# A change to a kernel

A Trainium2 kernel in raw Bass. Each change is traced through the code before it is run; then its result is given, and at the end why.

## The inputs

From the reference program:

~~~python
D_MODEL = 1024
BATCH = 1
SEQ = 1024
DEPTH = 1
CHUNK = 64
CONV_CH = D_MODEL // 2
CONV_WIDTH = 31
RET_HEADS = 8
RET_DV = (D_MODEL // 2) // RET_HEADS
RET_DK = RET_DV // 2
D_MIX = CONV_CH + RET_HEADS * RET_DV
N_MEM = 256
XATTN_HEADS = 4
XATTN_HEAD_DIM = D_MODEL // XATTN_HEADS
D_FF = 4 * D_MODEL
ROPE_BASE = 10000.0
EPS = 1e-6
IN_SPLITS = (CONV_CH, CONV_CH, RET_HEADS * RET_DK, RET_HEADS * RET_DK, RET_HEADS * RET_DV, RET_HEADS * RET_DV)
D_IN = sum(IN_SPLITS)
GRID_W = 64
CTX_LEN = 256
N_HEADS = 8
N_KV_HEADS = 2
HEAD_DIM = 64
GQA_GROUP = N_HEADS // N_KV_HEADS
ATT_WIDTH = N_HEADS * HEAD_DIM
KV_WIDTH = N_KV_HEADS * HEAD_DIM
CONV_WIDTH_2 = D_MODEL - ATT_WIDTH
CONV_GROUPS = 8
CONV_K = 3
WINDOW = 128
BLOCK = 128
ROPE_THETA = 10000.0
N_EXPERTS = 16
EC_CAPACITY_FACTOR = 2
D_EXPERT = 1024
IN_WIDTH = ATT_WIDTH + 2 * KV_WIDTH + 3 * CONV_WIDTH_2
_drawn_inputs = setup_inputs
def setup_inputs(seed=0):
    out = dict(first_inputs(seed))
    for name, value in second_inputs(seed + 1).items():
        if name != "x":
            out[name + "_2"] = value
    return out
def setup_inputs(seed=0):
    import zlib
    import numpy as np
    out = dict(_drawn_inputs(seed))
    spreads = {}
    factors = {'norm_mix_w': 2.868,
     'conv_b': 3.204,
     'conv_ln_w': 5.297,
     'conv_ln_b': 6.616,
     'ret_gn_w': 6.232,
     'norm_xattn_w': 8.0,
     'norm_mem_w': 8.0,
     'norm_mlp_w': 3.073,
     'ctx_2': 3.867,
     'b_ada_2': 4.615,
     'sink_2': 8.0,
     'g_ffn_2': 3.066}
    for name, (base, spread) in spreads.items():
        noise = np.random.default_rng([zlib.crc32(name.encode()), seed]).standard_normal(out[name].shape)
        drawn = base * np.exp(spread * noise) if base else spread * noise
        out[name] = __import__('jax').numpy.asarray(drawn.astype(out[name].dtype))
    for name, factor in factors.items():
        out[name] = (out[name] * factor).astype(out[name].dtype)
    return out
~~~

## The kernel

This version passes the check below. Parts that the changes do not touch are left out, as marked.

~~~python
from contextlib import ExitStack
import numpy as np
import concourse.bass as bass
from concourse import mybir
from concourse.alu_op_type import AluOpType as ALU
ACT = mybir.ActivationFunctionType
F32 = mybir.dt.float32
F32R = mybir.dt.float32r
BF16 = mybir.dt.bfloat16
I32 = mybir.dt.int32
U32 = mybir.dt.uint32
AX = mybir.AxisListType.X
P = 128
S = 1024
D = 1024
NT = S // P
KT = D // P
CC = 512
TAPS = 31
HALF_TAPS = 10
CONV_OPS = 4 * TAPS + 2 * HALF_TAPS
# ... lines 22 to 30 left out
NE, CAP = 16, 128
# ... lines 32 to 34 left out
CI = 0
CO = CI + P
CF = CO + P
CM = CF + 16
CC2 = CM + 2 * P
CSEL = CC2 + 2 * NT * 32
CPERS = CSEL + 8
# ... lines 42 to 56 left out
    tok = np.arange(S)
# ... lines 58 to 77 left out
def build(nc, x, mem, positions, norm_mix_w, w_in, conv_w, conv_b, conv_ln_w, conv_ln_b, ret_gn_w, w_out,
# ... lines 79 to 86 left out
    K = 1024
    O_RAW, O_WH, O_WL = BASE, BASE + 16 * K, BASE + 32 * K
    O_AH, O_AL = BASE + 48 * K, BASE + 80 * K
    O_R = BASE + 112 * K
    O_S = O_R + 80 * K + 512
    O_T = O_S + 7 * K + 256
    def at(name, shape, dt, off):
        return nc.alloc_sbuf_tensor_at(name, shape, dt, offset=off)
# ... lines 95 to 97 left out
    AH = at("act_hi", [P, 8, S], F32R, O_AH)
    AL = at("act_lo", [P, 8, S], F32R, O_AL)
    X = at("x_tokens", [P, NT, D], F32, O_R + 48 * K + 512)
# ... lines 101 to 104 left out
    CST = at("consts_sb", [P, CPERS], F32, o); o += CPERS * 4
    SS = at("sum_squares", [P, 64], F32, o); o += 256
    SD = at("root_mean_square", [P, 64], F32, o); o += 256
    RS = at("rms_scale", [P, 64], F32, o); o += 256
# ... lines 109 to 115 stand in the diff
    assert o <= O_T, (o, O_T)
    IDN = CST[:, CI:CI + P]
    ONESM = CST[:, CO:CO + P]
    COS2 = CST[:, CC2:CC2 + NT * 32].rearrange("p (t f) -> p t f", t=NT)
    SIN2 = CST[:, CC2 + NT * 32:CC2 + 2 * NT * 32].rearrange("p (t f) -> p t f", t=NT)
    U = at("conv_in", [P, 4, S + PADT], F32, O_R)
    YC = at("conv_out", [P, 4, S], F32, O_R + 16 * K + 512)
# ... lines 123 to 125 left out
    SQ = at("conv_squares", [P, 4, S], F32, O_R)
    CH = at("conv_hi", [P, 4, S], F32R, O_R + 16 * K + 512)
# ... lines 128 to 177 left out
    GF = at("gain_row_final", [P, D], F32, O_T + 4 * K)
# ... lines 179 to 195 left out
    assert o <= O_S
    P2 = at("w_probs", [P, 2, 640], F32, O_T)
    OTN = at("w_out_T", [P, 512], F32, O_T + 5 * K)
    PT4 = at("w_probs_T", [P, 2, 5, 4, P], F32, O_R + 8 * K)
    GT1 = at("gate_row1", [P, D], F32, O_R)
# ... lines 201 to 216 stand in the diff
    EW = [at(f"expert_w{i}", [P, 4, D], F32, O_WH + 16 * K * i) for i in range(6)]
    XS = at("expert_rows", [P, D], F32, O_R + 24 * K)
    XTH = at("expert_rows_T_hi", [P, 8, P], F32R, O_R + 28 * K)
    XTL = at("expert_rows_T_lo", [P, 8, P], F32R, O_T)
    EWH = [at(f"expert_w_hi{i}", [P, 4, D], F32R, a) for i, a in enumerate((O_RAW, O_R + 32 * K + 512, O_R + 64 * K + 512, O_R + 4 * K))]
    EWL = [at(f"expert_w_lo{i}", [P, 4, D], F32R, O_WH + 16 * K * i) for i in range(4)]
# ... lines 223 to 231 left out
    BK = [PAIR[i // 2][:, 512 * (i % 2):512 * (i % 2 + 1)] for i in range(8)]
    with ExitStack() as stack:
        def sem(name):
            return stack.enter_context(nc.semaphore(name))
        w_raw = [sem("w_raw0"), sem("w_raw1")]
        w_hi, w_ready, w_used = sem("w_hi_made"), sem("w_ready"), sem("w_used")
# ... lines 238 to 240 left out
        cst_in, x_in, vec_in, gain_in = sem("cst_in"), [sem(f"x_and_expert_w_in{t}") for t in range(NT)], sem("vec_in"), sem("gain_in")
        dve_link, act_link, pool_link = sem("dve_link"), sem("act_link"), sem("pool_link")
        links = {"dve": 0, "act": 0, "pool": 0}
        def dlink(ins):
            links["dve"] += 1
            ins.then_inc(dve_link, 1)
            nc.vector.wait_ge(dve_link, links["dve"])
# ... lines 248 to 305 left out
        def sp_load(b, half, src, width=512, when=None):
# ... lines 307 to 336 left out
        def tok(t):
            return slice(t * P, (t + 1) * P)
        def gemm_tokens(b, n0, lo=0, hi=NT, before=None, after=None, lhs=None, rhs_cols=(0, 512), lhs_k=None):
# ... lines 340 to 358 left out
        def gemm_features(b, n0, before=None, after=None, off=0):
# ... lines 360 to 401 left out
        def norm_hi(i, dst):
            for hb in range(2):
                q = 2 * i + hb
                nc.scalar.wait_ge(nm_tp, q + 1)
                nc.scalar.activation(dst[:, 4 * hb:4 * hb + 4, :], BK[4 + q % 4][:, :].rearrange("p (c n) -> p c n", c=4),
                                     ACT.Copy).then_inc(nm_hi, 1)
        def norm_lo(i, hi, dst):
            for hb in range(2):
                q = 2 * i + hb
                nc.vector.wait_ge(nm_hi, q + 1)
                nc.vector.tensor_tensor(dst[:, 4 * hb:4 * hb + 4, :],
                                        BK[4 + q % 4][:, :].rearrange("p (c n) -> p c n", c=4),
                                        hi[:, 4 * hb:4 * hb + 4, :], ALU.subtract).then_inc(nm_lo, 1)
# ... lines 415 to 447 left out
        def residual_dve(b, n0, ni, gain_count, loaded=None):
            for half in range(2):
                if half == 1:
                    nc.vector.wait_ge(gain_in, gain_count)
                for t in range(NT):
# ... lines 453 to 459 left out
                    nc.vector.tensor_tensor(xs, xs, acc(n), ALU.add).then_inc(acc_dve, 1)
# ... lines 461 to 470 left out
        ADA_COLS = 6 * D // 512
        ADA_BOTH = 2
# ... lines 473 to 483 stand in the diff
            sem(s) for s in ("ret_y_gated", "ret_sq", "ret_var", "ret_sd", "ret_yn", "ret_ty", "ret_hi", "ret_lo"))
        ret_gg, ret_in = sem("ret_gate_gained"), sem("ret_consts_in")
        ln_mean, ln_d, ln_sq, ln_var, ln_sd, ln_rstd, ln_yn, ln_silu, ln_hi, ln_lo = (
            sem("ln_" + s) for s in ("mean", "d", "sq", "var", "sd", "rstd", "yn", "silu", "hi", "lo"))
        x2_in = [sem(f"x_again{t}") for t in range(NT)]
        rows_in = sem("mem_and_ctx_rows_in")
        xa_s, xa_m, xa_e, xa_p, xa_t, xa_pt, xa_o, xa_hi, xa_lo = (
            sem("xa_" + s) for s in ("scores", "max", "exp", "probs", "probs_T", "copied", "out", "hi", "lo"))
        u_sq, u_hi, u_lo = sem("hidden_squared"), sem("hidden_hi_made"), sem("hidden_lo_made")
        mod_in, gain_made = sem("mod_rows_in"), sem("gain_made")
# ... lines 494 to 509 stand in the diff
        W_SPLIT = 4 * (B_W2 + 2)
        ex_xt, ex_xc, ex_g, ex_sg, ex_u, ex_he, ex_ht, ex_hc, ex_d, ex_y, ex_gv = (
            sem("ex_" + s) for s in ("rows_T", "rows_copied", "gate", "silu", "up", "hidden", "hidden_T", "hidden_copied",
# ... lines 513 to 518 left out
        def _(sp):
            sp.dma_start(GAIN[:, :], norm_mix_w.partition_broadcast(P)).then_inc(cst_in, 16)
            for t in range(NT):
                sp.dma_start(X[:, t, :], x[0, tok(t), :]).then_inc(x_in[t], 16)
                if t == 0:
                    sp.dma_start(CST[:, :], consts).then_inc(cst_in, 16)
# ... lines 525 to 543 left out
            with sp.Fori(0, NFB - 1) as f:
                for half in range(2):
                    sp.wait_ge(w_ready, f * 8 + 4 * B_ML + 2 * (half + 1))
                    sp.dma_start(two_rows(half), down_piece(f, half)).then_inc(w_raw[half], 16)
                for half in range(2):
                    sp.wait_ge(w_ready, f * 8 + 4 * (B_ML + 1) + 2 * (half + 1))
                    sp.dma_start(raw[:, half, :, :], up_piece(f + 1, half)).then_inc(w_raw[half], 16)
            for half in range(2):
                sp.wait_ge(w_ready, 4 * (B_I2 - 2) + 2 * (half + 1))
# ... lines 553 to 560 left out
            def load_expert(e, m, half, when=None):
                slot = 2 * m + half
                if when is not None:
                    sp.wait_ge(frees[slot], when)
# ... lines 565 to 569 left out
                sp.dma_start(EW[slot][:, :, :], src.rearrange("(k p) n -> p k n", p=P)).then_inc(ew_in[slot], 16)
# ... lines 571 to 593 left out
        def _(pool):
            def row(dst, src, s):
                nc.gpsimd.dma_start(dst, src.partition_broadcast(dst.shape[0])).then_inc(s, 16)
# ... lines 597 to 657 left out
            def mod_store(f, i):
                pool.wait_ge(mod_made, 2 * (f - 1) + (i + 1))
                pool.sem_inc(pool_link, 1)
                pool.dma_start(mod_d[:, bass.ds(1024 * (f - 1) + 512 * i, 512)], MODB[:, i, :],
                               accum_op=ALU.add).then_inc(mod_out[i], 16)
# ... lines 663 to 687 left out
            row(GC[:, :], g_mix_2[0], rows_in)
            row(SHC[:, :], mod_d[1, 0:D], rows_in)
# ... lines 690 to 692 left out
            row(RT2[:, :, :].rearrange("p a n -> p (a n)"), mod_d[1, D:2 * D], rows_in)
            pool.wait_ge(x_saved, 16 * NT)
            pool.wait_ge(nm_xn, N_CTX)
            pool.memset(KZ4[64:128, 0:4:2, :], 0.0).then_inc(kz_zero, 1)
            pool.memset(KZ4[0:64, 1:4:2, :], 0.0).then_inc(kz_zero, 1)
            pool.wait_ge(acc_ready, T_KV + 10)
            pool.memset(U2[:, :, 0:S + 2:S + 1], 0.0).then_inc(u2_pad, 1)
# ... lines 700 to 706 stand in the diff
                pool.dma_start(X[:, t, :], xsave_d[tok(t), :]).then_inc(x2_in[t], 16)
            pool.dma_start(WR[:, :, :], w_router_2[0].rearrange("(k p) n -> p k n", p=P)).then_inc(wr_in, 16)
            for t in range(NT):
                pool.wait_ge(x3_new, t + 1)
                pool.dma_start(acc_d[tok(t), :], X[:, t, :]).then_inc(x3_out, 16)
# ... lines 712 to 728 stand in the diff
                    continue
                if e == NE - 1:
                    pool.indirect_dma_start(XZ[:, :], None, acc_d[:, :], bass.IndirectOffsetOnAxis(ap=GI[:, e:e + 1], axis=0)).then_inc(xs_in, 16)
                    continue
                pool.wait_ge(ex_y, e + 2)
                pool.indirect_dma_start(acc_d[:, :], bass.IndirectOffsetOnAxis(ap=GI[:, e:e + 1], axis=0), YE[:, :], None,
                                        compute_op=ALU.add).then_inc(y_out, 16)
                pool.wait_ge(y_out, 16 * e + 16)
                pool.sem_inc(y_free, 1)
            pool.wait_ge(fin_out, 16 * NT)
            pool.wait_ge(pl_x, 8 + NT + 1)
            pool.indirect_dma_start(out[0], bass.IndirectOffsetOnAxis(ap=GI[:, NE - 1:NE], axis=0), XZ[:, :], None).then_inc(y_out, 16)
            pool.wait_ge(y_out, 16 * NE)
        @block.scalar
        def _(act):
# ... lines 744 to 753 left out
            act.wait_ge(c_tp, 1)
            act.activation(CS[:, :, :], BK[2][:, 0:16].rearrange("p (a k) -> p a k", a=2), ACT.Silu).then_inc(c_silu, 1)
# ... lines 756 to 765 left out
            act.wait_ge(trig, 1)
            act.activation(CS1[:, :, :, :], ANK[:, :, :, :], ACT.Sin).then_inc(trig, 1)
# ... lines 768 to 939 left out
            def rot_copy(r):
                act.wait_ge(rt_tp, r + 1)
                ps = BK[4 + r % 4]
                if r < 8:
                    act.activation(QT2[:, :, tok(r)], ps.rearrange("p (c n) -> p c n", c=4), ACT.Copy).then_inc(rt_cp, 1)
                    return
                act.wait_ge(kz_zero, 2)
# ... lines 947 to 950 left out
                act.activation(KZ4[64:128, 1, i_], ps[64:128, P:2 * P], ACT.Copy).then_inc(rt_cp, 1)
# ... lines 952 to 959 left out
            for m in range(8):
                if m == 0:
                    act.wait_ge(u2_pad, 1)
# ... lines 963 to 966 left out
                act.activation(U2[:, c, 1 + h * 512:1 + (h + 1) * 512], acc(T_CG + m), ACT.Copy).then_inc(acc_act, 1)
# ... lines 968 to 970 left out
            for c in range(4):
                act.activation(AH[:, 4 + c, :], C2[:, c, :], ACT.Copy).then_inc(c2_hi, 1)
            act.wait_ge(c2_lo, 4)
            for v in range(64 + 15):
# ... lines 975 to 988 left out
                if v >= 11 and (v - 11) % 8 == 0 and v < 64 + 11:
# ... lines 990 to 993 left out
                    act.activation(RLT[:, :], BK[6 + (t + 1) % 2][:, :], ACT.Copy).then_inc(at_rb, 1)
                if v >= 15 and (v - 15) % 8 == 0 and v < 64 + 15:
                    t = (v - 15) // 8
                    act.wait_ge(at_on, t + 1)
                    act.activation(AH[:, 0:4, tok(t)], OTN[:, :].rearrange("p (c n) -> p c n", c=4), ACT.Copy).then_inc(at_hi, 1)
            split_hi(B_W2 + 1)
            def router_exp(t):
# ... lines 1001 to 1009 stand in the diff
                    act.wait_ge(nm_tp, q + 1)
                    if t >= 2 and hb == 0:
                        act.wait_ge(rt_r, t - 1)
                    act.activation(HTR[:, t % 2, 4 * hb:4 * hb + 4, :], BK[4 + q % 2].rearrange("p (c n) -> p c n", c=4),
                                   ACT.Copy).then_inc(nm_hi, 1)
            for t in range(NT + 4):
                if 1 <= t <= NT:
                    h2_copy(t - 1)
                if t < NT:
                    act.wait_ge(x3_new, t + 1)
                    if t >= 2:
                        act.wait_ge(h2_out[t % 2], 16 * (t // 2))
                    elif t == 0:
                        act.wait_ge(gain_made, 3)
# ... lines 1024 to 1031 stand in the diff
                    act.activation(EWH[slot][:, 2 * j:2 * j + 2, :], EW[slot][:, 2 * j:2 * j + 2, :], ACT.Copy).then_inc(w_hi, 1)
            def expert_rows_hi(e):
                act.wait_ge(ex_xt, e + 1)
                act.activation(XTH[:, :, :], PAIR[3][:, :].rearrange("p (c n) -> p c n", c=8), ACT.Copy).then_inc(ex_xc, 1)
            expert_w_hi(0, 0)
            for n in range(2):
                act.wait_ge(h2_out[n], 16 * (NT // 2))
# ... lines 1039 to 1045 stand in the diff
                act.wait_ge(ex_g, e + 1)
                if not first:
                    act.wait_ge(ex_he, e)
                act.activation(SG[:, :], PAIR[0][:, :], ACT.Silu).then_inc(ex_sg, 1)
# ... lines 1050 to 1056 left out
                act.activation(HTE[:, :, :], PAIR[3][:, :].rearrange("p (c n) -> p c n", c=8), ACT.Copy).then_inc(ex_hc, 1)
# ... lines 1058 to 1064 left out
            act.wait_ge(ex_y, NE + 2)
            plain_stats(8 + NT, XZ[:, :], JB)
        @block.vector
        def _(dve):
            dve.wait_ge(cst_in, 32)
            for t in range(NT):
# ... lines 1071 to 1075 left out
                if t == 5:
                    dve.wait_ge(vec_in, 16 * 9)
                    dve.wait_ge(c_tp, 2)
                    dve.tensor_copy(VT[:, :, :], BK[3][:, 64:212].rearrange("p (c r) -> p c r", c=4)).then_inc(vt_sb, 1)
# ... lines 1080 to 1082 left out
            dve.tensor_copy(MKB[:, :, :], CST[:, CM:CM + 2 * P].rearrange("p (a n) -> p a n", a=2)).then_inc(vt_sb, 1)
            def angles():
# ... lines 1085 to 1106 left out
                dve.tensor_copy(POSF[:, 0:1], POS[:, 0:1]).then_inc(trig, 1)
# ... lines 1108 to 1118 left out
            def conv_tap(c, halves):
                j = taps_done[c][halves[0]]
                lo, n = 512 * halves[0], 512 * len(halves)
# ... lines 1122 to 1293 left out
            def ada_piece(f, i, both, first=False):
# ... lines 1295 to 1300 left out
                for k in (kk, kk + 1):
                    for v in vs:
# ... lines 1303 to 1305 left out
                        else:
                            dve.wait_ge(ada_n, done + (len(vs) * (k - 1) + v + 1))
                            ins = dve.scalar_tensor_tensor(out=sums, in0=w, scalar=CS[:, v, k:k + 1], in1=sums,
# ... lines 1309 to 1411 left out
            for j in range(3):
                for c in range(4):
                    if j == 0:
                        i_ = dve.tensor_scalar(C2[:, c, :], U2[:, c, 0:S], VT[:, c, 34:35], None, ALU.mult)
                    else:
                        dve.wait_ge(c2_n, 4 * (j - 1) + c + 1)
                        i_ = dve.scalar_tensor_tensor(out=C2[:, c, :], in0=U2[:, c, j:j + S], scalar=VT[:, c, 34 + j:35 + j],
                                                      in1=C2[:, c, :], op0=ALU.mult, op1=ALU.add)
                    i_.then_inc(c2_n, 1)
            dve.wait_ge(c2_n, 12)
# ... lines 1422 to 1428 left out
            for c in range(4):
                dve.wait_ge(c2_hi, c + 1)
                dve.tensor_tensor(AL[:, 4 + c, :], C2[:, c, :], AH[:, 4 + c, :], ALU.subtract).then_inc(c2_lo, 1)
            for v in range(64 + 16):
                if 2 <= v <= 65 and v % 2 == 1:
                    probs_copy(v - 2, dve.tensor_copy, dve, at_c)
                if v < 64:
# ... lines 1436 to 1441 left out
                    if h == 7:
                        dve.wait_ge(at_m, v + 1)
                        dve.tensor_tensor(ES2[:, 8 * t:8 * t + 8], NM2[:, 8 * t:8 * t + 8], SINK[:, :], ALU.add).then_inc(at_sx, 1)
                if v >= 9 and (v - 9) % 8 == 0 and v < 64 + 9:
# ... lines 1446 to 1449 left out
                    dlink(dve.reciprocal(ls, ls))
                    if t >= 1:
                        dve.wait_ge(at_rt, t)
                    dve.tensor_copy(RLX[:, :, :, :], ls.rearrange("p (c a) -> p c a", a=2).unsqueeze(3).to_broadcast([P, 4, 2, AD])
# ... lines 1454 to 1458 left out
                    dve.tensor_tensor(OTN[:, :], BK[6 + t % 2][:, :], RLT[:, :], ALU.mult).then_inc(at_on, 1)
                if v >= 16 and (v - 16) % 8 == 0 and v < 64 + 16:
                    t = (v - 16) // 8
# ... lines 1462 to 1467 stand in the diff
            dve.wait_ge(gain_made, 3)
            def router_max(t):
                dve.wait_ge(rt_r, t + 1)
                dlink(dve.tensor_reduce(RST[:, 2, t:t + 1], BK[6 + t % 2][:, 0:NE], AX, ALU.max))
                dve.tensor_scalar(RST[:, 0, t:t + 1], RST[:, 2, t:t + 1], -1.0, None, ALU.mult).then_inc(rt_m, 1)
# ... lines 1473 to 1482 stand in the diff
                            split_lo(B_W2 + 1)
                        n = T_W2 + 8 * half + t
# ... lines 1485 to 1490 left out
                        i_ = dve.tensor_tensor(xs, xs, tmp, ALU.add)
                        if half == 1:
                            i_.then_inc(x3_new, 1)
                        else:
                            dlink(i_)
                    if half == 1:
                        if t < NT:
                            norm_rows(N_EXP + t, X[:, t, :], shift=SHIFT)
# ... lines 1499 to 1519 stand in the diff
                if not first:
                    dve.wait_ge(ex_ht, e)
                dve.tensor_tensor(HE[:, :], SG[:, :], PAIR[1][:, :], ALU.mult).then_inc(ex_he, 1)
            def expert_y(e1):
                dve.wait_ge(ex_y, e1)
                dve.tensor_copy(GVC[:, :], GV[:, bass.ds(e1 - 1, 1)] if not isinstance(e1, int) else GV[:, e1 - 1:e1]).then_inc(ex_gv, 1)
# ... lines 1526 to 1528 left out
                dve.scalar_tensor_tensor(out=YE[:, :], in0=PAIR[2][:, :], scalar=GVC[:, 0:1], in1=GT2[:, :], op0=ALU.mult,
                                         op1=ALU.mult).then_inc(ex_y, 1)
            def expert_w_lo(slot, e):
                for j in range(2):
                    c = slice(2 * j, 2 * j + 2)
                    dve.wait_ge(w_hi, 8 * e + (W_SPLIT + 2 * slot + j + 1))
                    dve.tensor_tensor(EWL[slot][:, c, :], EW[slot][:, c, :], EWH[slot][:, c, :], ALU.subtract).then_inc(w_ready, 1)
            def expert_rows_lo(e):
                dve.wait_ge(ex_xc, e + 1)
                dve.tensor_tensor(XTL[:, :, :], PAIR[3][:, :].rearrange("p (c n) -> p c n", c=8), XTH[:, :, :],
                                  ALU.subtract).then_inc(ex_xl, 1)
            def expert_dve(e, first=False, more=True):
                if more:
                    expert_w_lo(0, e + 1)
                expert_hidden(e, first)
                if more:
                    expert_w_lo(1, e + 1)
                    expert_rows_lo(e + 1)
                    expert_w_lo(2, e + 1)
# ... lines 1548 to 1557 stand in the diff
            expert_y(NE - 1)
            expert_hidden(NE - 1)
            dve.wait_ge(ex_y, NE)
            dve.tensor_copy(GVC[:, :], GV[:, NE - 1:NE]).then_inc(ex_gv, 1)
            dve.wait_ge(ex_gv, NE)
            dve.wait_ge(gain_in, 64)
# ... lines 1564 to 1566 left out
            for half in range(2):
                cols = slice(512 * half, 512 * (half + 1))
# ... lines 1569 to 1571 left out
                dve.tensor_tensor(XZ[:, cols], XZ[:, cols], YE[:, cols], ALU.add).then_inc(ex_y, 1)
            plain_rows(8 + NT, XZ[:, :])
        @block.tensor
        def _(pe):
# ... lines 1576 to 1579 left out
            pe.transpose(BK[2][:, 0:16], C8[:, :], CST[0:16, CI:CI + 16]).then_inc(c_tp, 1)
            for c in range(4):
                m = pe.transpose(BK[3][:, 64 + 37 * c:64 + 37 * (c + 1)], VEC[:, c * P:(c + 1) * P], CST[0:37, CI:CI + 37])
            m.then_inc(c_tp, 1)
            for i, (c, part, h) in enumerate(CONV_ORDER):
# ... lines 1585 to 1587 left out
                if i == 2:
                    pe.wait_ge(c_silu, 1)
                if i == 3:
                    pe.wait_ge(vt_sb, 1)
# ... lines 1592 to 1595 left out
                for k in range(8):
                    if i % 8 == 0 and k % 2 == 0:
                        pe.wait_ge(w_ready, 4 * b + k // 2 + 1)
# ... lines 1599 to 1631 left out
            def ret_sum(t):
                if t >= 1:
# ... lines 1634 to 1637 left out
                    for g in range(2):
                        pe.matmul(BK[7][:, 256 * g:256 * (g + 1)], QX[:, t % 2, g, :], STATE[:, g, :], start=(g == 0), stop=False,
                                  skip_group_check=True)
# ... lines 1641 to 1683 left out
            def mixed_lhs(t):
                def hi(k):
                    return (CH if k < 4 else AH)[:, k, tok(t)]
                def lo(k):
# ... lines 1688 to 1839 left out
            pe.wait_ge(rt_cp, 18)
            pe.wait_ge(acc_dve, freed(T_BG + 7)[1])
            for v in range(64 + 11):
# ... lines 1843 to 1875 left out
                if 6 <= v <= 69:
# ... lines 1877 to 1887 left out
                    for n in range(part + more * (part > 0), part + more + 1):
                        for par in range(2):
                            m = pe.matmul(BK[6 + t % 2][64 * par:64 * par + 64, 256 * kv:256 * kv + 256],
                                          V2[:, keys[n], 64 * kv:64 * kv + 64], PT4[:, g % 2, n, par:4:2, :], start=(n == 0),
                                          stop=(n == len(keys) - 1), skip_group_check=True)
                    if part == 3:
                        m.then_inc(at_o, 1)
            pe.wait_ge(at_lo, 8)
            pe.wait_ge(c2_lo, 4)
            gemm_tokens(B_W2, T_W2)
# ... lines 1898 to 1925 stand in the diff
                    m = pe.transpose(PAIR[3][:, k * P:(k + 1) * P], XS[:, k * P:(k + 1) * P], IDN)
                m.then_inc(ex_xt, 1)
            def product(pair, lhs, slot, e, full, half_done):
                for k in range(8):
                    if k % 4 == 0:
                        pe.wait_ge(ew_in[slot + k // 4], 16 * e + 32)
                    for half in range(2):
                        m = pe.matmul(PAIR[pair][:, 512 * half:512 * (half + 1)], lhs[:, k, :],
                                      EW[slot + k // 4][:, k % 4, 512 * half:512 * (half + 1)], start=(k == 0), stop=(k == 7))
# ... lines 1935 to 1937 left out
            def split_product(pair, slot, e, full, half_done):
                for k in range(8):
                    w = slot + k // 4
                    if k % 2 == 0:
                        pe.wait_ge(w_ready, 8 * e + (W_SPLIT + 2 * slot + k // 2 + 1))
                    for half in range(2):
                        c = slice(512 * half, 512 * (half + 1))
                        m = mm3(PAIR[pair][:, c], XTH[:, k, :], XTL[:, k, :], EWH[w][:, k % 4, c], EWL[w][:, k % 4, c], k == 0, k == 7)
# ... lines 1946 to 1958 stand in the diff
                pe.wait_ge(ex_y, e1)
                product(2, HTE, 4, e1 - 1, ex_d, ew_half[2])
            def hidden_T(e, copies):
                pe.wait_ge(ex_he, e + 1)
                pe.wait_ge(ex_xl, copies)
                for k in range(8):
                    m = pe.transpose(PAIR[3][:, k * P:(k + 1) * P], HE[:, k * P:(k + 1) * P], IDN)
# ... lines 1966 to 1972 stand in the diff
            with pe.Fori(1, NE - 1) as e:
                gate_up(e)
                pe.wait_ge(ex_hc, e)
# ... lines 1976 to 1978 left out
            pe.wait_ge(ex_xl, NE)
            pe.wait_ge(ex_sg, NE - 1)
            split_product(0, 0, NE - 1, ex_g, ew_half[0])
            down(NE - 1)
            pe.wait_ge(ex_he, NE - 1)
            split_product(1, 2, NE - 1, ex_u, ew_half[1])
            hidden_T(NE - 1, NE)
            pe.wait_ge(ex_hc, NE)
            pe.wait_ge(ex_y, NE)
# ... lines 1988 to 2010 left out
~~~

## The check

Each version is built for the chip and then run in the instruction-level simulator with its race detector on. The run must end, and the outputs must be finite and agree with the reference within bounds. A version can fail by a data race, a semaphore race, a deadlock, NaN or inf, wrong values, a read of memory that it has not written, or a refusal by the build. The simulator fills memory that was never written with NaN and refuses most reads of bytes that still belong to an earlier tile.

## Change 1, to the kernel above

~~~diff
--- before.py
+++ after.py
@@ -109,7 +109,9 @@
     VT = at("vectors_T", [P, 4, 37], F32, o); o += 608
     CS = at("silu_c", [P, 2, 8], F32, o); o += 64
     IDB = at("identity_bf16", [P, P], BF16, o); o += 256
-    MKB = at("masks_bf16", [P, 2, P], BF16, o); o += 512
+    MKB = at("masks_bf16", [P, 2, P], BF16, o)
+    TRI = at("ones_to_column", [P, P], BF16, o)
+    ONEB = at("ones_bf16", [P, P], BF16, o + 256); o += 512
     SINK = at("sink_row", [P, 8], F32, o); o += 32
     NSINK = at("minus_sink", [P, 8], F32, o); o += 32
     EPSC = at("eps_col", [P, 1], F32, o); o += 32
@@ -201,16 +203,28 @@
     SCT = at("scale_row", [P, D], F32, O_R + 4 * K)
     T1 = at("gated", [P, 2, 512], F32, O_T)
     HTR = at("router_in_T", [P, 2, 8, P], F32, O_R + 8 * K)
-    WR = at("router_w", [P, 8, NE], F32, O_R + 16 * K + 512)
-    o = O_R + 17 * K
+    o = O_R + 20 * K
+    WR = at("router_w", [P, 8, NE], F32, o); o += 512
     RST = at("router_stats", [P, 4, 8], F32, o); o += 128
     REX = at("router_exp", [P, 2, NE], F32, o); o += 128
-    AFF = at("affinity", [P, 2, NE], F32, o); o += 128
-    AFT = at("affinity_T", [NE, S], F32, o); o += 4096
-    TV = at("top_values", [NE, CAP], F32, o); o += 512
-    TI = at("top_index", [NE, CAP], U32, o); o += 512
-    TIF = at("top_index_f32", [NE, CAP], F32, o); o += 512
-    assert o <= O_R + 24 * K
+    SOT = at("slot_of_token", [P, NT, NE], F32, o); o += 512
+    RSEL = at("token_and_gate", [P, NT, NE, 5], BF16, o); o += 1280
+    IOTA = at("slot_numbers", [P, CAP], F32, o); o += 512
+    GGS = at("chosen", [P, NE, 5], F32, o); o += 320
+    TIDF = at("chosen_token", [P, NE], F32, o); o += 64
+    GVT = at("chosen_gate", [P, NE], F32, o); o += 64
+    assert o <= O_R + 23 * K + 512
+    o = O_R + 28 * K
+    AFFALL = at("affinity", [P, NT, 32], F32, o); o += 1024
+    LST = at("affinity_lists", [P, 2 * P], F32, o)
+    SOP = at("slot_parts", [P, 2, NT, NE], F32, o); o += 1024
+    SRT = at("sorted_lists", [P, CAP], F32, o); o += 512
+    MRG = at("other_list", [P, CAP], F32, o); o += 512
+    GRST = at("gate_rest", [P, NT, NE], F32, O_R + 62 * K + 512)
+    MSK = at("chosen_masks", [P, 2, NT, NE], BF16, o)
+    BIT = at("merged_lists", [P, 2, CAP], F32, o); o += 1024
+    assert o <= O_R + 32 * K
+    OHB = at("one_hot", [P, 6, NT, CAP], BF16, O_R + 52 * K + 512)
     GV = at("gates", [P, NE], F32, O_R + 23 * K + 512)
     GI = at("token_of_slot", [P, NE], U32, O_R + 23 * K + 576)
     GVC = at("gate_now", [P, 1], F32, O_R + 23 * K + 640)
@@ -473,11 +487,11 @@
         ada_in = [sem("ada_in0"), sem("ada_in1")]
         bias_in, mod_made, mod_out = sem("bias_in"), sem("mod_made"), [sem("mod_out0"), sem("mod_out1")]
         ada_n, ada_free, ada_acc = sem("ada_products"), sem("ada_piece_used"), sem("ada_acc")
-        c_tp, c_silu = sem("c_transposed"), sem("c_silu")
-        vt_sb = sem("vectors_ready")
+        c_tp, c_silu = sem("c_transposed"), sem("c_silu_then_masks")
+        vt_sb = sem("vectors_then_ones_ready")
         pad_done = sem("pad_done")
-        trig = sem("trig_ready")
-        conv_n = sem("conv_ops")
+        trig = sem("trig_then_token_gates_ready")
+        conv_n = sem("conv_ops_then_one_hot")
         ret_tp, ret_qx, ret_k, ret_kz = sem("ret_qk_T"), sem("ret_q_decayed"), sem("ret_k_copied"), sem("ret_kz")
         ret_s, ret_st, ret_y, ret_kv, ret_state = (sem(s) for s in ("ret_s", "ret_masked", "ret_y_sum", "ret_kv_sum", "ret_state_new"))
         ret_yg, ret_sq, ret_var, ret_sd, ret_yn, ret_ty, ret_hi, ret_lo = (
@@ -494,16 +508,17 @@
         wr_in, gt2_in = sem("router_w_in"), sem("gate_row2_in")
         pl_sq, pl_sd, pl_x = sem("final_sum"), sem("final_rms"), sem("final_rows")
         x_saved = sem("x_saved")
-        rt_tp, rt_cp, kz_zero = sem("rot_transposed"), sem("rot_copied"), sem("k_zeroed")
-        u2_pad, c2_n, c2_hi, c2_lo = sem("short_conv_pad"), sem("short_conv_ops"), sem("short_conv_hi"), sem("short_conv_lo")
+        rt_tp, rt_cp, kz_zero = sem("rot_transposed"), sem("rot_copied"), sem("k_zeroed_then_slots")
+        u2_pad, c2_n, c2_hi, c2_lo = sem("short_conv_pad"), sem("short_conv_ops_then_chosen"), sem("short_conv_hi"), sem("short_conv_lo")
         at_s, at_m, at_e, at_t, at_c, at_ca, at_o = (
             sem("wa_" + s) for s in ("scores", "max", "exp", "probs_T", "copied_dve", "copied_act", "out_T"))
         at_sx, at_es, at_rl, at_rt, at_rb, at_on, at_hi, at_lo = (
             sem("wa_" + s) for s in ("sink_sum", "sink_exp", "inverse", "inverse_T", "inverse_copied", "normed", "hi", "lo"))
         h2_out, x3_out = [sem("h2_out0"), sem("h2_out1")], sem("x3_out")
-        x3_new, rt_r, rt_m, rt_e, rt_a, rt_at, rt_ac = (
-            sem("router_" + s) for s in ("x", "sum", "max", "exp", "aff", "aff_T", "aff_copied"))
-        tk, tk_tp, tk_out = sem("topk"), sem("topk_T"), sem("topk_out")
+        x3_new, rt_r, rt_m, rt_e, rt_a, rt_at = (
+            sem("router_" + s) for s in ("x", "sum", "max", "exp", "aff", "aff_T"))
+        tk, tk_tp, tk_out = sem("smallest_chosen"), sem("smallest_chosen_T"), sem("chosen_out")
+        sel_c, sel_r, sel_m, sel_p, oh_made, oh_done = vt_sb, trig, c_silu, kz_zero, conv_n, c2_n
         ew_in, ew_half = x_in[:6], [sem(f"expert_w_half{i}") for i in range(3)]
         xs_in, y_out, y_free = sem("expert_rows_in"), sem("expert_out_stored"), sem("expert_out_free")
         ex_xl = sem("ex_rows_lo")
@@ -700,7 +715,10 @@
             pool.wait_ge(c2_lo, 4)
             row(GT1[:, :], mod_d[0, 2 * D:3 * D], mod_in)
             row(SCT[:, :], mod_d[0, 4 * D:5 * D], mod_in)
+            pool.memset(AFFALL[:, :, :], -1.0)
             pool.wait_ge(at_lo, 8)
+            for t in range(NT):
+                pool.memset(RSEL[:, t, :, 0], float(P * t))
             row(GAIN[:, :], g_ffn_2[0], mod_in)
             row(SHIFT[:, :], mod_d[0, 3 * D:4 * D], mod_in)
             for t in range(NT):
@@ -712,17 +730,36 @@
                 pool.wait_ge(nm_xn, N_EXP + t + 1)
                 pool.dma_start(h2_d[tok(t), :], XN[:, t % 2, :]).then_inc(h2_out[t % 2], 16)
             row(GT2[:, :], mod_d[0, 5 * D:6 * D], gt2_in)
+            def first_w_lo(slot):
+                for j in range(2):
+                    c = slice(2 * j, 2 * j + 2)
+                    pool.wait_ge(w_hi, W_SPLIT + 2 * slot + j + 1)
+                    pool.tensor_tensor(EWL[slot][:, c, :], EW[slot][:, c, :], EWH[slot][:, c, :], ALU.subtract).then_inc(w_ready, 1)
             pool.wait_ge(x3_out, 16 * NT)
+            pool.wait_ge(rt_a, NT)
+            aff = AFFALL[:, :, 0:NE]
+            pool.tensor_copy(RSEL[:, :, :, 2], aff).then_inc(sel_r, 1)
+            pool.wait_ge(sel_r, 3)
+            pool.tensor_tensor(GRST[:, :, :], aff, RSEL[:, :, :, 2], ALU.subtract).then_inc(sel_r, 1)
+            pool.wait_ge(sel_r, 4)
+            pool.tensor_copy(RSEL[:, :, :, 3], GRST[:, :, :]).then_inc(sel_r, 1)
+            pool.wait_ge(sel_r, 5)
+            pool.tensor_tensor(RSEL[:, :, :, 4], GRST[:, :, :], RSEL[:, :, :, 3], ALU.subtract).then_inc(sel_r, 1)
+            first_w_lo(0)
+            first_w_lo(1)
             for n in range(2):
                 pool.wait_ge(h2_out[n], 16 * (NT // 2))
-            pool.wait_ge(tk_out, 1)
-            row(GF[:, :], g_final_2, gain_in)
             pool.sem_inc(y_free, 1)
             def gather(e):
                 pool.indirect_dma_start(XS[:, :], None, h2_d[:, :], bass.IndirectOffsetOnAxis(ap=GI[:, e:e + 1], axis=0)).then_inc(xs_in, 16)
+            pool.wait_ge(tk_out, 1)
             gather(0)
+            row(GF[:, :], g_final_2, gain_in)
+            first_w_lo(2)
+            first_w_lo(3)
             for e in range(-2, NE):
                 if e < NE - 3:
+                    pool.wait_ge(tk_out, 2 if e < 1 else 3)
                     pool.wait_ge(ex_xt, e + 3)
                     gather(e + 3)
                 if e < 0:
@@ -1001,9 +1038,6 @@
                 act.wait_ge(rt_m, t + 1)
                 act.activation(REX[:, t % 2, :], BK[6 + t % 2][:, 0:NE], ACT.Exp, bias=RST[:, 0, t:t + 1],
                                accum_out=RST[:, 1, t:t + 1]).then_inc(rt_e, 1)
-            def router_copy(t):
-                act.wait_ge(rt_at, t + 1)
-                act.activation(AFT[:, tok(t)], BK[6 + t % 2][0:NE, P:2 * P], ACT.Copy).then_inc(rt_ac, 1)
             def h2_copy(t):
                 for hb in range(2):
                     q = 2 * (N_EXP + t) + hb
@@ -1024,8 +1058,6 @@
                     norm_stats(N_EXP + t, X[:, t, :])
                 if 2 <= t < NT + 2:
                     router_exp(t - 2)
-                if 3 <= t < NT + 3:
-                    router_copy(t - 3)
             def expert_w_hi(slot, e):
                 act.wait_ge(ew_in[slot], 16 * e + 32)
                 for j in range(2):
@@ -1039,7 +1071,6 @@
             expert_w_hi(1, 0)
             act.wait_ge(x3_out, 16 * NT)
             expert_w_hi(2, 0)
-            act.wait_ge(tk_out, 1)
             expert_w_hi(3, 0)
             expert_rows_hi(0)
             def expert_act(e, more=True, first=False):
@@ -1462,6 +1493,8 @@
                     dve.wait_ge(at_hi, t + 1)
                     dve.tensor_tensor(AL[:, 0:4, tok(t)], OTN[:, :].rearrange("p (c n) -> p c n", c=4), AH[:, 0:4, tok(t)],
                                       ALU.subtract).then_inc(at_lo, 1)
+            dve.memset(ONEB[:, :], 1.0)
+            dve.tensor_scalar(TRI[:, :], CST[:, CM:CM + P], 0.0, None, ALU.is_ge).then_inc(sel_c, 1)
             dve.wait_ge(mod_in, 64 + 64)
             dve.scalar_tensor_tensor(out=GAIN[:, :], in0=SCT[:, :], scalar=1.0, in1=GAIN[:, :], op0=ALU.add,
                                      op1=ALU.mult).then_inc(gain_made, 1)
@@ -1473,10 +1506,12 @@
             def router_norm(t):
                 dve.wait_ge(rt_e, t + 1)
                 dlink(dve.reciprocal(RST[:, 3, t:t + 1], RST[:, 1, t:t + 1]))
-                if t >= 2:
-                    dve.wait_ge(rt_at, t - 1)
-                dve.tensor_scalar(AFF[:, t % 2, :], REX[:, t % 2, :], RST[:, 3, t:t + 1], None, ALU.mult).then_inc(rt_a, 1)
+                dve.tensor_scalar(AFFALL[:, t, 0:NE], REX[:, t % 2, :], RST[:, 3, t:t + 1], None, ALU.mult).then_inc(rt_a, 1)
             for half in range(2):
+                if half == 1:
+                    dve.wait_ge(sel_c, 4)
+                    dve.tensor_copy(IOTA[:, :], BK[7][:, 0:P])
+                    dve.tensor_scalar(RSEL[:, :, :, 1], BK[7][:, P:P + 1].unsqueeze(2).to_broadcast([P, NT, NE]), -1.0, None, ALU.add)
                 for t in range(NT + (4 if half else 0)):
                     if t < NT:
                         if t == 7 and half == 0:
@@ -1499,21 +1534,52 @@
                         if 2 <= t < NT + 2:
                             router_max(t - 2)
                             router_norm(t - 2)
-            dve.wait_ge(rt_ac, 8)
+            dve.wait_ge(rt_at, 1)
             for r in range(CAP // 8):
-                v8 = TV[:, 8 * r:8 * r + 8]
-                dlink(dve.max(out=v8, in_=AFT[:, :]))
-                indexed = dve.max_index(out=TI[:, 8 * r:8 * r + 8], in_max=v8, in_values=AFT[:, :])
+                v8 = SRT[:, 8 * r:8 * r + 8]
+                lst = LST[:, :] if r else BK[4][:, 0:2 * P]
+                dlink(dve.max(out=v8, in_=lst))
                 if r < CAP // 8 - 1:
-                    dlink(dve.match_replace(out=AFT[:, :], in_to_replace=v8, in_values=AFT[:, :], imm_value=-1.0))
-            dlink(indexed)
-            dve.tensor_copy(TIF[:, :], TI[:, :]).then_inc(tk, 1)
+                    dlink(dve.match_replace(out=LST[:, :], in_to_replace=v8, in_values=lst, imm_value=-1.0))
+            dve.tensor_copy(MRG[0:32, :], SRT[64:96, ::-1])
+            dlink(dve.tensor_copy(MRG[32:64, :], SRT[96:128, ::-1]))
+            dlink(dve.tensor_tensor(BIT[0:64, 0, :], SRT[0:64, :], MRG[0:64, :], ALU.max))
+            for n, dist in enumerate((64, 32, 16, 8, 4, 2, 1)):
+                a, b = (BIT[0:64, i, :].rearrange("p (b a d) -> p b a d", a=2, d=dist) for i in (n % 2, 1 - n % 2))
+                dve.tensor_tensor(b[:, :, 0, :], a[:, :, 0, :], a[:, :, 1, :], ALU.max)
+                dlink(dve.tensor_tensor(b[:, :, 1, :], a[:, :, 0, :], a[:, :, 1, :], ALU.min))
+            dlink(dve.tensor_copy(MRG[0:32, :], BIT[32:64, 1, ::-1]))
+            dlink(dve.tensor_tensor(BIT[0:32, 0, :], BIT[0:32, 1, :], MRG[0:32, :], ALU.max))
+            dlink(dve.tensor_reduce(SRT[0:32, 0:1], BIT[0:32, 0, :], AX, ALU.min))
+            dve.tensor_copy(MRG[0:32, :], SRT[0:32, 0:1].to_broadcast([32, CAP])).then_inc(tk, 1)
             dve.wait_ge(tk_tp, 1)
-            dve.tensor_copy(GV[:, :], BK[6][:, 0:NE])
-            dve.tensor_copy(GI[:, :], BK[6][:, 64:64 + NE]).then_inc(tk_out, 1)
-            dve.wait_ge(tk_out, 1)
-            dve.sem_inc(ex_y, 1)
-            dve.wait_ge(gt2_in, 16)
+            least = BK[5][:, 0:NE].unsqueeze(1).to_broadcast([P, NT, NE])
+            dve.tensor_tensor(MSK[:, 0, :, :], AFFALL[:, :, 0:NE], least, ALU.is_gt)
+            dve.tensor_tensor(MSK[:, 1, :, :], AFFALL[:, :, 0:NE], least, ALU.is_equal).then_inc(sel_m, 1)
+            dve.wait_ge(sel_p, 3)
+            dlink(dve.tensor_tensor(SOP[:, :, :, :], BK[5][:, 256:512].rearrange("p (a t e) -> p a t e", a=2, e=NE), MSK[:, :, :, :],
+                                    ALU.mult))
+            dlink(dve.tensor_tensor(SOT[:, :, :], SOP[:, 0, :, :], SOP[:, 1, :, :], ALU.add))
+            dve.wait_ge(x3_out, 16 * NT)
+            def one_hot(e):
+                if e >= 6:
+                    dve.wait_ge(oh_done, 12 + e - 5)
+                dve.tensor_tensor(OHB[:, e % 6, :, :], SOT[:, :, e].unsqueeze(2).to_broadcast([P, NT, CAP]),
+                                  IOTA[:, :].unsqueeze(1).to_broadcast([P, NT, CAP]), ALU.is_equal).then_inc(oh_made, 1)
+            def chosen(lo, hi, bank):
+                dve.wait_ge(oh_done, 12 + hi)
+                dlink(dve.tensor_copy(GGS[:, lo:hi, :], BK[bank][:, 5 * lo:5 * hi].rearrange("p (e n) -> p e n", n=5)))
+                dlink(dve.tensor_tensor(TIDF[:, lo:hi], GGS[:, lo:hi, 0], GGS[:, lo:hi, 1], ALU.add))
+                dve.tensor_copy(GI[:, lo:hi], TIDF[:, lo:hi]).then_inc(tk_out, 1)
+                dlink(dve.tensor_tensor(GVT[:, lo:hi], GGS[:, lo:hi, 2], GGS[:, lo:hi, 3], ALU.add))
+                dlink(dve.tensor_tensor(GV[:, lo:hi], GVT[:, lo:hi], GGS[:, lo:hi, 4], ALU.add))
+            one_hot(0)
+            chosen(0, 1, 4)
+            for e in range(1, 4):
+                one_hot(e)
+            chosen(1, 4, 5)
+            one_hot(4)
+            one_hot(5)
             def expert_hidden(e, first=False):
                 dve.wait_ge(ex_sg, e + 1)
                 dve.wait_ge(ex_u, e + 1)
@@ -1548,10 +1614,13 @@
                     expert_w_lo(3, e + 1)
                 if not first:
                     expert_y(e)
-            expert_w_lo(0, 0)
             expert_rows_lo(0)
-            for slot in range(1, 4):
-                expert_w_lo(slot, 0)
+            for e in range(6, NE):
+                one_hot(e)
+            chosen(4, NE, 4)
+            dve.sem_inc(ex_y, 1)
+            dve.wait_ge(gt2_in, 16)
+            dve.wait_ge(w_ready, W_SPLIT + 8)
             expert_dve(0, first=True)
             with dve.Fori(1, NE - 1) as e:
                 expert_dve(e)
@@ -1898,28 +1967,49 @@
             def router(t):
                 pe.wait_ge(nm_hi, 2 * (N_EXP + t) + 2)
                 if t >= 2:
-                    pe.wait_ge(rt_ac, t - 1)
+                    pe.wait_ge(rt_e, t - 1)
                 else:
                     pe.wait_ge(wr_in, 16)
                 for k in range(8):
                     m = pe.matmul(BK[6 + t % 2][:, 0:NE], HTR[:, t % 2, k, :], WR[:, k, :], start=(k == 0), stop=(k == 7))
                 m.then_inc(rt_r, 1)
-            def aff_transpose(t):
-                pe.wait_ge(rt_a, t + 1)
-                pe.transpose(BK[6 + t % 2][0:NE, P:2 * P], AFF[:, t % 2, :], IDN).then_inc(rt_at, 1)
             def route(t):
                 if 1 <= t <= NT:
                     norm_transpose(N_EXP + t - 1, banks=2, free=nm_hi)
                 if 2 <= t < NT + 2:
                     router(t - 2)
-                if 3 <= t < NT + 3:
-                    aff_transpose(t - 3)
+            pe.wait_ge(sel_c, 3)
+            pe.matmul(BK[7][:, 0:P], ONEB[:, :], TRI[:, :], start=True, stop=True)
+            pe.matmul(BK[7][:, P:P + 1], TRI[:, :], ONEB[:, 0:1], start=True, stop=True).then_inc(sel_c, 1)
             gemm_tokens(B_W2 + 1, T_W2 + 8, after=route)
-            for t in range(NT, NT + 3):
+            for t in range(NT, NT + 2):
                 route(t)
+            pe.wait_ge(rt_a, NT)
+            pe.transpose(BK[4][:, 0:P], AFFALL[:, 0:4, :].rearrange("p t e -> p (t e)"), IDN)
+            pe.transpose(BK[4][:, P:2 * P], AFFALL[:, 4:8, :].rearrange("p t e -> p (t e)"), IDN).then_inc(rt_at, 1)
             pe.wait_ge(tk, 1)
-            pe.transpose(BK[6][:, 0:NE], TV[:, :], CST[0:NE, CI:CI + NE])
-            pe.transpose(BK[6][:, 64:64 + NE], TIF[:, :], CST[0:NE, CI:CI + NE]).then_inc(tk_tp, 1)
+            pe.transpose(BK[5][:, 0:32], MRG[0:32, :], CST[0:32, CI:CI + 32]).then_inc(tk_tp, 1)
+            pe.wait_ge(sel_m, 2)
+            slots = BK[5][:, 256:512].rearrange("p (a t e) -> p a t e", a=2, e=NE)
+            pe.matmul(BK[5][:, 256:512], TRI[:, :], MSK[:, :, :, :].rearrange("p a t e -> p (a t e)"), start=True, stop=False)
+            for t in range(NT):
+                n = NT - 1 - t
+                if n:
+                    for a in range(2):
+                        pe.matmul(slots[:, a, t + 1:NT, :], ONEB[:, :], MSK[:, a, t, :].unsqueeze(1).to_broadcast([P, n, NE]),
+                                  start=False, stop=False, skip_group_check=True)
+                m = pe.matmul(slots[:, 1, :, :], ONEB[:, :], MSK[:, 0, t, :].unsqueeze(1).to_broadcast([P, NT, NE]),
+                              start=False, stop=(t == NT - 1), skip_group_check=True)
+            m.then_inc(sel_p, 1)
+            def chosen_of(e):
+                pe.wait_ge(oh_made, CONV_OPS + e + 1)
+                bank = 5 if 1 <= e < 4 else 4
+                for t in range(NT):
+                    m = pe.matmul(BK[bank][:, 5 * e:5 * e + 5], OHB[:, e % 6, t, :], RSEL[:, t, e, :], start=(t == 0), stop=(t == NT - 1))
+                m.then_inc(oh_done, 1)
+            pe.wait_ge(sel_r, 6)
+            for e in range(6):
+                chosen_of(e)
             def rows_T(e):
                 pe.wait_ge(xs_in, 16 * e + 16)
                 for k in range(8):
@@ -1946,13 +2036,11 @@
                     if k == 3:
                         m.then_inc(half_done, 1)
                 m.then_inc(full, 1)
-            def gate_up(e, first=False):
+            def gate_up(e):
                 pe.wait_ge(ex_xl, e + 1)
-                if not first:
-                    pe.wait_ge(ex_sg, e)
+                pe.wait_ge(ex_sg, e)
                 split_product(0, 0, e, ex_g, ew_half[0])
-                if not first:
-                    pe.wait_ge(ex_he, e)
+                pe.wait_ge(ex_he, e)
                 split_product(1, 2, e, ex_u, ew_half[1])
             def down(e1):
                 pe.wait_ge(ex_hc, e1)
@@ -1966,7 +2054,11 @@
                 m.then_inc(ex_ht, 1)
             pe.wait_ge(tk_out, 1)
             rows_T(0)
-            gate_up(0, first=True)
+            pe.wait_ge(ex_xl, 1)
+            split_product(0, 0, 0, ex_g, ew_half[0])
+            for e in range(6, NE):
+                chosen_of(e)
+            split_product(1, 2, 0, ex_u, ew_half[1])
             pe.wait_ge(ex_xl, 1)
             rows_T(1)
             hidden_T(0, 2)
~~~

### Trace

1. Hunks in order.
 - SBUF map: MKB loses its own bump; TRI at the same offset, ONEB 256 bytes on.
 - Router scratch: WR to O_R+20K; SOT, RSEL, IOTA, GGS, TIDF, GVT after it; AFFALL, LST/SOP, SRT, MRG, MSK/BIT from O_R+28K; GRST at O_R+62K+512; OHB at O_R+52K+512.
 - Semaphores: aliases sel_c=vt_sb, sel_r=trig, sel_m=c_silu, sel_p=kz_zero, oh_made=conv_n, oh_done=c2_n; rt_ac dropped.
 - Pool: AFFALL and RSEL memsets, RSEL parts, first_w_lo, gather waits.
 - Scalar: router_copy and a tk_out wait removed.
 - Vector: TRI/ONEB, AFFALL, IOTA, sort of lists, masks, slots, one_hot, chosen.
 - Tensor: counting matmuls, transposes, chosen_of, expert 0 gate and up interleaved.

2. Space. WR starts at O_R+20480 and takes 8·16·4=512. RST 128, REX 128, SOT 8·16·4=512, RSEL 8·16·5·2=1280, IOTA 512, GGS 320, TIDF 64, GVT 64 sum to 3008. The end is 20480+512+3008=24000, and the limit is 23·1024+512=24064. It fits, and GV at 24064 begins after it. The second block is 1024+1024+512+512+1024=4096, ending exactly at 32K. SOP is 2·8·16·4=1024, equal to LST. MSK is 2·8·16·2=512, inside BIT. OHB is 6·8·128·2=12288, from 52K+512 to 64K+512.

3. Overlap with X, which runs from O_R+48K+512 to 80K+512. OHB covers X columns from 4K to 16K, that is tokens t=1..3. GRST at 62K+512 lies in X t=3, and also in OHB's sixth slot (62K+512 is 52K+512+5·2048). Is X still being read? Vector waits `x3_out, 16 * NT` before one_hot, and Pool waits the same before GRST. X's other readers include the ACT statistics and DVE norm_rows, which precede rt_a through the router chain. EWH[2] at O_R+64K+512 starts where OHB ends. EWH[1] covers 32K+512 to 48K+512. EWH[3] covers O_R+4K to 20K, and WR at 20K starts after it. HTR at 8K..16K lies inside EWH[3]: expert_w_hi(3,0) writes it.

4. GRST against OHB slot 5. one_hot(5) writes MSK-like data there after chosen(1,4), which waits `oh_done, 12 + 4`. PE issues chosen_of only after `pe.wait_ge(sel_r, 6)`, which Pool's last GRST read raises. So one_hot(5) follows the GRST reads. Does sel_r reach 6? Printed trig increments include ACT's `act.wait_ge(trig, 1)` then inc, and DVE's POSF copy: two before (1, then 2). Pool adds 3,4,5,6. `pool.wait_ge(sel_r, 3)` agrees.

5. EWH[3] and its freed wait. ACT formerly waited `tk_out,1` before expert_w_hi(3,0), because AFT and others lay in 17K..20K. Now those bytes hold nothing new; WR moved to 20K. HTR's last reader is router(7); ACT's router_exp(7) waits rt_m(7), which waits rt_r 8, so HTR is free before. SCT at 4K..8K: was read to make GAIN before. The residual `tmp` is elsewhere. This closes.

6. AFFALL region 28K..32K is XTH, `expert_rows_T_hi` at O_R+28K, 4K bytes. XTH is written by ACT expert_rows_hi(0) after `ex_xt, 1`; PE rows_T(0) waits xs_in 16, i.e. gather(0), which Pool issues after tk_out 1. Who still reads the region then? AFFALL is read by MSK (before), and by Pool RSEL copies (before, as sel_r 6 gates chosen). MSK is read by PE matmuls before sel_p. SOP is read into SOT on DVE, earlier. chosen(0,1) increments tk_out after oh_done, after all of these. SOT and IOTA sit at 21K..23K, outside. Region closed: one_hot(6..) reads only SOT, IOTA. OHB also stays clear of XTH.

7. XS at O_R+24K..28K. gather(0) writes it after tk_out 1. GV, GI, GVC are at 23K+512 and up, ending before 24K. REX and the rest are below 24K. PT4 at 8K, size 2·5·4·128·4=20480, spans 8K..28K; its readers finish before at_lo 8. RSEL memset waits `pool.wait_ge(at_lo, 8)`: at_lo 8 follows at_o for every t, so PT4 reads are done. WR's DMA is issued after that too.

8. AFFALL memset stands before `at_lo, 8`, after `c2_lo, 4`. Region 28K..32K: PT4 ends at 28K exactly. What else lies there during attention? The short-convolution tensors (U2, C2) and the window-attention tensors (QT2, KZ4, V2) are in left-out lines. c2_lo 4 shows C2 and U2 are free, so the place suggests one of those; the line that decides is left out, and GT1, SCT at 0..8K use the same wait. Not settled, no fault shown. The memset of -1.0 needs ordering with DVE's AFFALL writes: DVE later waits sel_c and mod_in; mod_in 128 needs the GAIN and SHIFT rows issued by Pool after its `at_lo` wait. Does this order the memset's completion? The rows are Pool-issued DMAs, after the memset in program order. DMA issue by Pool is software descriptor work on the Q7 cores.

9. That question bears on RSEL too: RSEL memset has no increment. RSEL[...,0] is read by PE's chosen_of, gated on sel_r 6, which later Pool compute instructions raise. The Trainium skill says the GPSIMD queue is strict FIFO and each core runs its own share in order; cores write their own partitions, so completion of a later Pool instruction on all 128 partitions implies all earlier shares are finished. For RSEL this closes. For AFFALL, the padding columns 16..31 are written by the memset and read by PE after rt_a (DVE). The order PE←DVE←mod_in DMA←Pool rests on FIFO of Pool. A further path exists: x3_out and h2 DMAs are later Pool instructions too, and the `u2_pad` memset earlier follows the same habit of later-instruction signalling. Columns 0..15 are overwritten by DVE after `gain_made,3`, behind mod_in. Strict FIFO supports this order on the chip, though a detector that ignores DMA issue as a completion would object.

10. TRI/ONEB over MKB. MKB's reader is PE in window attention; DVE writes after its own at_lo loop, having waited at_hi 8, hence at_o for all. MKB's use is as matmul mask in scores, before. TRI reads `CST[:, CM:CM+P] >= 0`: mask columns, additive causal presumably; the 0/negative pattern is in left-out lines. ONEB memset then TRI with inc: DVE completes in order; the inc covers both, FIFO on one engine. sel_c count: vt_sb has VT (1) and MKB (2) printed; then TRI 3, PE 4. `pe.wait_ge(sel_c, 3)`, `dve.wait_ge(sel_c, 4)` agree.

11. BK[7] count matmuls: columns 0:128 ONEB·TRI gives column sums, i.e. 1..128 when TRI[k,m]=(k≤m); columns 128:129 gives `TRI.T @ 1`, m+1 at partition m. The second with start=True clears bits over the bank only, not data. Overwrites of later router output: router(1) uses BK[7] at 0:16, after rt wait? router(1) waits nm_hi, which follows x3_new from half 1, which DVE does after reading BK[7]. DVE reads at `half == 1` start. Before: BK[7]'s last attention reader is RLT copy/OTN multiply, done before sel_c 3 on DVE; ACT's RLT copy precedes at_on. But does gemm_tokens half 0 use BK[7]? acc() banks are four of BK[0..3] likely, since norm transposes use 4..7 here. Bank closes by the routing use.
 RSEL[:,:,:,1] writes p+1-1=p by `[P,1]` unsqueezed to [P,1,1], broadcast to [P,8,16]. 0..127 is exact in bf16; 128t up to 896 is exact too.

12. Sort. LST row 32·(t%4)+e holds 128 tokens t<4 in columns 0:128 and t≥4 in 128:256. So four lists per expert, at partition groups 0,32,64,96, each 256 long; the top 128 per list in 16 rounds. dve.max on BK[4], match_replace reading PSUM and writing LST: one PSUM tensor input. Padding rows are -1.0, finite; match_replace with -1 is harmless, since only the least of experts 0..15 is used. Merge: elementwise max of descending A and reversed B gives the top 128, bitonic; seven stages sort: n=0 reads BIT 0 writes 1, n=6 reads 0 writes 1. Final in slot 1, as read. The second max takes the top 128, min gives the threshold. Operands: `SRT[64:96, ::-1]` into MRG[0:32] is single input, allowed. MRG copy unlinked then linked: the second DVE completion after the first, and the link covers both in FIFO. a[:, :, 0]/a[:, :, 1] start in quadrant 0.

13. Threshold bank: MRG [32,128] broadcast transposed with the 32×32 identity gives BK[5][p,e]=threshold. fp32 transpose is exact. `least` in PSUM and AFFALL in SBUF: one PSUM input. Slots at BK[5][256:512], first matmul start=True clears the whole bank's bits, not the data; by then sel_m 2 shows DVE read `least`. c_silu: one increment by ACT earlier, so 2 agrees. kz_zero: two memsets, so 3 agrees.
 Ones: column n accumulates TRI·MSK inclusive count, plus later tiles, plus total of gt for the equals. Sums start over the 256 columns all written; start=False sub-slices with skip_group_check. The `stop=False` is on the first matmul, and the last stop only on half the columns.
 The slot is masked: gt slots 1..G, eq slots from G+1; extra ties exceed 128 and match no IOTA. Nonchosen 0 matches none. Correct.

14. SOP multiply reads PSUM and MSK bf16, into SOP over LST; LST's last read was match_replace/max. MSK over BIT: BIT's last read precedes tk. SOT reads SOP linked.
 one_hot(0): the SOT add is linked. conv_n: PE waits CONV_OPS+e+1, CONV_OPS=144, agreeing if the conv made 144 increments. c2_n stands at 12, so `oh_done, 12 + hi`.

15. PSUM of chosen_of. Bank 4 columns 0:5 for e=0, bank 5 for 1..3, bank 4 for 4..15. chosen(0,1) reads bank 4 while PE may write bank 4? one_hot(4) is issued on DVE after chosen(1,4), so PE's chosen_of(4) waits it. chosen(1,4) reads bank 5 after hi=4. Start flags clear bits only. Pool writes nothing. BK[4] LST read precedes. But BK[4], BK[5] are PAIR[2]; gate/up come on PAIR[0], PAIR[1], and chosen_of(6..) precedes up. PAIR[2] is written by down(1..) in gate_up(1)'s wake; DVE read GGS before expert_dve(0), and down waits ex_y e1, incremented by `sem_inc(ex_y, 1)` after chosen(4,NE). Ordered. rows_T(0) writes PAIR[3] (BK 6,7): last reads are router_exp by ACT at rt_e, and rt_a NT is waited by PE. Ordered.

16. Deadlock check. DVE: expert_rows_lo(0) needs ex_xc 1 ← ACT after expert_w_hi(3,0), rows_T(0) ← gather(0) ← tk_out 1. ACT hi needs ew_in, with waits for h2_out and x3_out between the slots. PE: gate 0 needs ex_xl 1 and w_ready from Pool first_w_lo(0),(1). Pool issues slots 0,1 before gather(0), slots 2,3 after; no wait on DVE beyond tk_out 1 ← sel_r 6 done earlier. DVE one_hot(6) waits oh_done 12+1; one_hot(11) waits 18, oh 6 ← PE chosen_of(5), before; one_hot(12) waits 19, chosen_of(6) after split_product(0). PE proceeds: w_ready from Pool. ex_xl 1 came before one_hot(6). Then `w_ready, W_SPLIT + 8`. Pool `wait_ge(tk_out, 2 if e < 1 else 3)`: e=-2 gathers 1 on tk_out 2, then ex_xt 1; e=0 gathers 3 with tk_out 2 (covers experts 1..3); e=1 gathers 4, tk_out 3. No cycle.

17. w_ready order: earlier increments reach W_SPLIT from DVE split_lo(B_W2+1) before; Pool adds the next eight in order, then DVE's expert_w_lo(0,1) follows `w_ready, W_SPLIT + 8`. One updater at a time. Could Pool's first increment precede DVE's last split_lo? Pool waits rt_a NT from DVE, later than split_lo. Closed. EWL slots at O_WH: EWL[i] overlays EW[i]: `EWL[slot]` subtract in place, elementwise; as before. EW slots 0..5 from O_WH up to O_WH+96K reach O_R exactly, so EWH is separate.

18. GPSIMD inputs are SBUF only: AFFALL, RSEL, GRST, EW, EWH. RSEL columns interleave DVE's column 1 with Pool's column 0: disjoint bytes; DVE write is before rt_a. PE sees column 1 through rt_a. F32R output of Pool for EWL is a rounding write; the Trainium skill does not say otherwise.

19. Semaphore re-use. vt_sb waits at PE `vt_sb, 1`, done long before. trig, conv_n, c2_n waits were all met by earlier phases. y_free and gain_in: gain row GF is moved after gather(0); GF at O_T+4K..8K, while XTL is at O_T..4K. DVE `gain_in, 64` unchanged. The old GF wait of tk_out 1 still precedes it.

20. Weighing: space, slots, counts and the selection arithmetic close. Riskiest access is the padded AFFALL memset with no increment of its own and an unseen earlier owner at O_R+28K..32K; `pool.wait_ge(c2_lo, 4)` and Pool's FIFO ahead of the mod_in rows are what close it, and the printed lines show no fault. Next is PSUM banks 4 and 5, where oh_made and oh_done order the `chosen_of` sums and their reads. A pass is forecast, with some doubt over that memset.

Verdict before the run: it passes the check (chance of passing: 69 in 100).

### Result

The version failed with a data race.

~~~text
RaceCondition: Single-core race (core 0)
WRITE(affinity_155) without proper synchronization with prior op WRITE(affinity_155) which is Pool instruction #148, but this WRITE is only synchronized with Pool instructions through #145.
Prior Instruction I-678 :  PL Memset out=[dt.float32@affinity_155_set:[[256, 128], [1, 256]]] mode=Const constant=3212836864 
Current Instruction I-6091 : DVE TensorScalarPtr wait:S[dve_link]>=257 out=[dt.float32@affinity_155_set:[[256, 128], [1, 16]]] in=[dt.float32@router_exp_148_set:[[32, 128], [1, 16]], dt.float32@router_stats_147_set+24:[[32, 128], [1, 1]]] op0=AluOpType.mult reverse0=False op1=AluOpType.bypass reverse1=False apply_transpose=False is_tensor_scalar_addr=False is_scalar_tensor_tensor=False is_tensor_tensor_scan=False negate_second_output=False  update:S[router_aff]++1
~~~

## Why change 1 failed

Another version passed the same check. Against the failing version (the hunks that bear on the fault; 3 others are left out):

~~~diff
--- before.py
+++ after.py
@@ -715,10 +715,10 @@
             pool.wait_ge(c2_lo, 4)
             row(GT1[:, :], mod_d[0, 2 * D:3 * D], mod_in)
             row(SCT[:, :], mod_d[0, 4 * D:5 * D], mod_in)
-            pool.memset(AFFALL[:, :, :], -1.0)
+            pool.memset(AFFALL[:, :, :], -1.0).then_inc(u2_pad, 1)
             pool.wait_ge(at_lo, 8)
             for t in range(NT):
-                pool.memset(RSEL[:, t, :, 0], float(P * t))
+                pool.memset(RSEL[:, t, :, 0], float(P * t)).then_inc(u2_pad, 1)
             row(GAIN[:, :], g_ffn_2[0], mod_in)
             row(SHIFT[:, :], mod_d[0, 3 * D:4 * D], mod_in)
             for t in range(NT):
@@ -1509,9 +1509,10 @@
                 dve.tensor_scalar(AFFALL[:, t, 0:NE], REX[:, t % 2, :], RST[:, 3, t:t + 1], None, ALU.mult).then_inc(rt_a, 1)
             for half in range(2):
                 if half == 1:
+                    dve.wait_ge(u2_pad, 2 + NT)
                     dve.wait_ge(sel_c, 4)
-                    dve.tensor_copy(IOTA[:, :], BK[7][:, 0:P])
-                    dve.tensor_scalar(RSEL[:, :, :, 1], BK[7][:, P:P + 1].unsqueeze(2).to_broadcast([P, NT, NE]), -1.0, None, ALU.add)
+                    dve.tensor_scalar(IOTA[:, :], BK[7][:, 0:P], 1.0, None, ALU.add)
+                    dve.tensor_copy(RSEL[:, :, :, 1], BK[7][:, P:P + 1].unsqueeze(2).to_broadcast([P, NT, NE]))
                 for t in range(NT + (4 if half else 0)):
                     if t < NT:
                         if t == 7 and half == 0:
~~~

The message names the pair: Pool's `pool.memset(AFFALL[:, :, :], -1.0)` (256 floats per partition, constant -1.0) and DVE's `dve.tensor_scalar(AFFALL[:, t, 0:NE], REX[:, t % 2, :], ...)`, 16 floats. The memset carries no `then_inc`. The printed links from Pool work after it to DVE are DMA completions: `dve.wait_ge(mod_in, 64 + 64)` directly, and `wr_in` and `h2_out` by way of PE and ACT. Those waits are met by the completion of DMAs Pool issued later, so they prove the DMAs, not the memset, which Pool had not waited for. The message has DVE synchronized with Pool only through #145, and the memset is #148. The deciding rule, from the message and the code, is that completion of a DMA issued after a compute instruction does not show that instruction complete, unless the issuing engine had waited for it or drained before the DMA.

The repair puts `.then_inc(u2_pad, 1)` on the memset and on the eight `RSEL` memsets, and adds `dve.wait_ge(u2_pad, 2 + NT)` before half 1, where every DVE write of AFFALL stands. The count is 1 (the U2 pad) + 1 + 8 = 10 = 2 + NT. The same hunk also raises by one the constant added to `BK[7]` for `IOTA` and `RSEL` column 1; the lines that would explain this are left out, and it does not touch this race. This is a cure: the wait rests on the memset's own completion.

The Trainium skill (GPSIMD engine) says consecutive Pool instructions are no barrier between Q7 cores, and that a pair of cores generates descriptors. Whether a late memset could overwrite affinities with -1.0 on the chip is not shown here (not run); the long gap makes it unlikely.

The trace in hindsight. Step 9 went wrong. Step 8 asked the right question, whether the rows order "the memset's completion", and step 9 answered "Strict FIFO supports this order on the chip", even adding that "a detector that ignores DMA issue as a completion would object". Step 20 then rested the pass on that FIFO. It was assumed that a DMA's semaphore speaks for the Pool compute before it on every core. The printed code showed otherwise: the AFFALL memset has no `then_inc`, while the neighbouring `pool.memset(U2[...], 0.0).then_inc(u2_pad, 1)` has one and ACT waits on it.

Step 9 also cites that memset as "later-instruction signalling"; it signals itself. Its argument for RSEL column 0 is sound: `sel_r` is raised by later Pool compute over the same 128 partitions. A core finishes its shares in order, so those completions cover it. The space sums of step 2 recount correctly. Two slips did not bear on the verdict: step 6 puts SOT at 21K, but it starts at O_R+20.75K, and step 13 says "plus later tiles" where the code adds the counts of earlier tiles to later ones.

To carry over. When a Pool memset fills a buffer that another engine later overwrites in part, look for an increment on that memset and a wait by the writer. A semaphore raised by a DMA that Pool issues afterwards does not stand for the memset's completion, unless Pool had waited for the memset or drained before that DMA.
